# A change to a kernel

A Trainium2 kernel in raw Bass. Each change is traced through the code before it is run; then its result is given, and at the end why.

## The inputs

From the reference program:

~~~python
D_MODEL = 1024
BATCH = 1
SEQ = 512
DEPTH = 1
N_META = 16
N_HEADS = 8
HEAD_DIM = 128
ATTN_WIDTH = N_HEADS * HEAD_DIM
N_IDX_HEADS = 8
IDX_DIM = 64
TOPK_MAX = 256
CONV_WIDTH = D_MODEL
CONV_K = 3
D_FF = ((8 * D_MODEL // 3 + 255) // 256) * 256
Q_BLOCK = 128
EPS = 1e-6
IDX_SCALE = (N_IDX_HEADS ** -0.5) * (IDX_DIM ** -0.5)
_PROJ_SIZES = [ATTN_WIDTH, ATTN_WIDTH, ATTN_WIDTH,
               N_IDX_HEADS * IDX_DIM, IDX_DIM, N_IDX_HEADS,
               CONV_WIDTH, CONV_WIDTH, CONV_WIDTH,
               D_MODEL, D_MODEL]
PROJ_WIDTH = int(sum(_PROJ_SIZES))
PROJ_SPLITS = [int(s) for s in np.cumsum(_PROJ_SIZES)[:-1]]
CHUNK = 64
MIX = D_MODEL
W_LRU = MIX // 2
LRU_BLOCKS = 8
LRU_BW = W_LRU // LRU_BLOCKS
LRU_C = 8.0
CONV_A = 4
SB_HEADS = 4
SB_DH = MIX // 4 // SB_HEADS
SB_W = SB_HEADS * SB_DH
DF_HEADS = 4
DF_DV = MIX // 4 // DF_HEADS
DF_DQK = DF_DV // 2
DF_W = DF_HEADS * DF_DV
D_FF_2 = ((8 * D_MODEL // 3 + 255) // 256) * 256
CONV_FF = 3
def setup_inputs(seed=0):
    out = dict(first_inputs(seed))
    for name, value in second_inputs(seed + 1).items():
        if name != "x":
            out[name + "_2"] = value
    return out
def setup_inputs(seed=0):
    import zlib
    import numpy as np
    out = dict(_drawn_inputs(seed))
    spreads = {}
    factors = {'norm_ffn_g': 3.501,
     'norm1_g_2': 3.212,
     'conv_a_b_2': 8.476,
     'b_rgate_2': 35.903,
     'b_igate_2': 33.338,
     'lam_k1_2': 8.0,
     'subln_g_2': 28.665,
     'norm2_g_2': 11.413,
     'conv_ff_b_2': 23.593,
     'final_g_2': 22.953}
    for name, (base, spread) in spreads.items():
        noise = np.random.default_rng([zlib.crc32(name.encode()), seed]).standard_normal(out[name].shape)
        drawn = base * np.exp(spread * noise) if base else spread * noise
        out[name] = __import__('jax').numpy.asarray(drawn.astype(out[name].dtype))
    for name, factor in factors.items():
        out[name] = (out[name] * factor).astype(out[name].dtype)
    return out
~~~

## The kernel

This version passes the check below. Parts that the changes do not touch are left out, as marked.

~~~python
from contextlib import ExitStack
import numpy as np
import concourse.bass as bass
from concourse import mybir
F32 = mybir.dt.float32
F32R = mybir.dt.float32r
I32 = mybir.dt.int32
ALU = mybir.AluOpType
ACT = mybir.ActivationFunctionType
AX = mybir.AxisListType
P = 128
D = 1024
KC = D // P
T = 512
META = 16
N = T + META
HALF = N // 2
BANK = 512
QB = T // P
HEADS = 8
# ... lines 21 to 23 left out
ROUNDS = (TOPK + PADS) // 8
# ... lines 25 to 28 left out
FFC = FF // P
GROUPS = [(0, 8), (8, 8), (16, 6)]
# ... lines 31 to 38 left out
C_Q, C_K, C_V, C_QI, C_KI, C_CU, C_CB, C_CC, C_GA, C_GB = 0, 1024, 2048, 3072, 3584, 3656, 4680, 5704, 6728, 7752
# ... lines 40 to 45 left out
FIRST, COUNT, OWNER, LETGO = {}, {}, {}, {}
CREDIT = 2
_p, _n = 0, {"act": CREDIT, "dve": CREDIT}
for _name, _count, _owner in STAGES:
    FIRST[_name], COUNT[_name], OWNER[_name] = _p, _count, _owner
    LETGO[_name] = dict(_n)
    if _owner == "both":
        _n["dve"] += _count // 3
        _n["act"] += _count * 2 // 3
    else:
        _n[_owner] += _count
# ... lines 57 to 63 stand in the diff
SBW = [T - P * i for i in range(QB)]
SBO = [sum(SBW[:i]) for i in range(QB)]
SBT = sum(SBW)
SB_BANKS = [(0, SBO[0], SBW[0]), (1, SBO[1], SBW[1]), (2, SBO[2], SBW[2] + SBW[3])]
V_MIX, V_CW, V_FFN, V_FIN, V_N1, V_CAW, V_CAB, V_BR, V_BI, V_LAM, V_N2, V_FIN2, V_ROWS = 0, 8, 32, 40, 48, 56, 72, 76, 80, 84, 88, 96, 104
def two_blocks(nc, x, meta_tokens, norm_mix_g, w_in, w_attn_out, conv_w, w_conv_out, w_out, norm_ffn_g, w_gate,
# ... lines 70 to 72 left out
    with ExitStack() as ctx:
        def sem(name):
            return ctx.enter_context(nc.semaphore(name))
        top = [(nc.sbuf_base + 63) // 64 * 64]
        def region(nbytes):
            at = top[0]
            top[0] += (nbytes + 31) // 32 * 32
            return [at, top[0]]
        def place(reg, name, shape, dt=F32):
            nbytes = int(np.prod(shape[1:])) * 4
            t = nc.alloc_sbuf_tensor_at(name, shape, dt, offset=reg[0])
            reg[0] += (nbytes + 31) // 32 * 32
            assert reg[0] <= reg[1], (name, reg)
            return t
        def again(reg, start):
# ... lines 88 to 97 stand in the diff
        before = solo("before", [P, P])
        hide = solo("hide", [P, P])
        VEC = solo("VEC", [P, 3, P])
# ... lines 101 to 115 left out
        AH = place(r_a, "AH", [P, KC, N], F32R)
        AL = place(r_a, "AL", [P, KC, N], F32R)
# ... lines 118 to 127 left out
        KT = place(r_b, "KT", [P, HEADS, N])
        V = place(r_b, "V", [P, 5, D])
# ... lines 130 to 134 left out
        BH = place(rb3, "BH", [P, KC, T], F32R)
        BL = place(rb3, "BL", [P, KC, T], F32R)
# ... lines 137 to 150 left out
        GB = place(rx2, "GB", [P, KC, T])
# ... lines 152 to 158 left out
        H = place(ru2, "H", [P, KC, T])
# ... lines 160 to 169 left out
        HG = place(again(r_g, g0), "HG", [P, KC, T])
# ... lines 171 to 176 left out
        R = place(rs2, "R", [P, T])
# ... lines 178 to 190 left out
        PT = place(rt3, "PT", [P, 2, 5 * P])
# ... lines 192 to 195 left out
        T1 = place(rt4, "T1", [P, 4, T])
        T2 = place(rt4, "T2", [P, 2, T])
        rt9 = again(r_t, t0)
        RF = place(rt9, "RF", [P, T])
        SQB = place(rt9, "SQB", [P, 2, T])
        SSB = place(rt9, "SSB", [P, T])
        US = place(again(r_t, rt4[0]), "US", [P, 4, T])
        SQT = place(rt4, "SQT", [P, 2, T])
        SS = place(rt4, "SS", [P, T])
# ... lines 205 to 216 left out
        PJ = ctx.enter_context(nc.psum_tensor("PJ", [P, 2, 2, BANK], F32))
        PX = ctx.enter_context(nc.psum_tensor("PX", [P, 2, BANK], F32))
        PB = ctx.enter_context(nc.psum_tensor("PB", [P, 2, BANK], F32))
        PB6, PB7 = PB[:, 0, :], PB[:, 1, :]
        OUT_BANKS = [PJ[:, 0], PJ[:, 1], PX[:, :, :], PJ[:, 0]]
        INDEX_BANKS = [PX[:, :, :].rearrange("p a n -> p (a n)"), PB[:, :, :].rearrange("p a n -> p (a n)")]
        TURNED_Y, TAIL_P = PJ[:, 0, 1, :], PJ[:, 1, 1, :]
        SB_Z = [PX[:, 0, :], PX[:, 1, :], PB6]
        SB_TAIL = [PB7, PJ[:, 0, 1, :], PJ[:, 1, 1, :]]
        SB_OUT = PX[:, 0, :]
# ... lines 227 to 233 stand in the diff
        dve_seen, act_seen = sem("dve_seen"), sem("act_seen")
        panel_done = sem("panel_done")
        freed = {"act": sem("freed_act"), "dve": sem("freed_dve")}
# ... lines 237 to 248 left out
        LATE = ["ffn", "n1", "n2", "fin2"]
        ss_added = {n: sem(f"ss_added_{n}") for n in LATE}
# ... lines 251 to 253 left out
        a_hi, a_lo = sem("a_hi"), sem("a_lo")
        b_hi, b_lo = sem("b_hi"), sem("b_lo")
# ... lines 256 to 262 left out
        qs_ready, qk_done, logits_ready, max_ready = sem("qs_ready"), sem("qk_done"), sem("logits_ready"), sem("max_ready")
        exp_done, rinv_ready, p_turned, pt_ready = sem("exp_done"), sem("rinv_ready"), sem("p_turned"), sem("pt_ready")
        pv_done, ys_ready, y_turned, y_ready = sem("pv_done"), sem("ys_ready"), sem("y_turned"), sem("y_ready")
# ... lines 266 to 281 left out
        oc_sq, oc_root, oc_ready, oc_turned = sem("oc_sq"), sem("oc_root"), sem("oc_ready"), sem("oc_turned")
        hg_ready, out_ready_dve = sem("hg_ready"), sem("out_ready_dve")
        out_turned, out_ready, stored = sem("out_turned"), sem("out_ready"), sem("stored")
# ... lines 285 to 290 stand in the diff
            return ap.rearrange("p (a n) -> p a n", a=2) if w == N else ap
        A_USE, B_USE = {}, {}
        for _use, _pieces in ((A_USE, [("mix", KC), ("conv", KC), ("mixed", KC), ("act0", 8), ("act1", 8), ("act2", 6), ("n2", KC)]),
                              (B_USE, [("y", KC), ("ffn", KC), ("n1", KC), ("m2", 7), ("ff0", 8), ("ff1", 8), ("ff2", 6)])):
# ... lines 295 to 301 left out
        def _(sp):
# ... lines 303 to 306 left out
            def rows(at, tile, src, n):
# ... lines 308 to 320 left out
            rows(2 * FFC, 2, flat(conv_ff_b), 2 * FFC)
            sp.dma_start(GSUB[:], subln_g[0].partition_broadcast(P)).then_inc(small_loaded, 16)
            for n, v in enumerate((lam_q1, lam_k1, lam_q2, lam_k2)):
                sp.dma_start(LAMV[:, n, :], v[0].partition_broadcast(P)).then_inc(small_loaded, 16)
# ... lines 325 to 338 stand in the diff
                return lambda i, j: (wa if j % 2 == 0 else wb)[:, bass.ds(i * (2 * P) + ((ca if j % 2 == 0 else cb) + j // 2 * P), P)]
            def gate_up(name, wa, ca, wb, cb, g):
                c0, n = GROUPS[g]
                run(FIRST[name], n // 2, pairs(wa, ca + c0 * P, wb, cb + c0 * P))
            def down(name, w, g):
                c0, n = GROUPS[g]
                run(FIRST[name], 2, columns(w[c0 * P:(c0 + n) * P], 0))
# ... lines 346 to 359 stand in the diff
                    sp.wait_ge(h_stored, 16)
                    sp.wait_ge(a_lo, A_USE["conv"] + KC)
                    sp.dma_start(H[:], h_scratch).then_inc(h_loaded, 16)
            for g in range(3):
                gate_up(f"gu{g}", w_gate[0], 0, w_up[0], 0, g)
                down(f"dn{g}", w_down[0], g)
# ... lines 366 to 372 stand in the diff
            run(FIRST["sqk"], 1, columns(w2, 1024))
            two("sv", 1536)
            run(FIRST["wo2a"], 1, columns(w_out_2[0][0:D // 2], 0, 2 * P))
            run(FIRST["wo2b"], 1, columns(w_out_2[0][D // 2:D], 0, 2 * P))
# ... lines 377 to 379 left out
            for b in range(QB):
                sp.wait_ge((out_ready, out_ready_dve)[b % 2], b // 2 + 1)
                sp.dma_start(out[0, b * P:(b + 1) * P, :], OUT[:, b]).then_inc(stored, 16)
            sp.wait_ge(stored, 16 * QB)
        @block.gpsimd
        def _(pool):
# ... lines 386 to 392 left out
            pool.iota(DISTI[:], [[-1, T]], base=T - P, channel_multiplier=1).then_inc(consts_ready, 1)
            pool.affine_select(out=ident[:], in_=ident[:], compare_op=ALU.not_equal, fill=1.0, base=0,
                               pattern=[[-1, P]], channel_multiplier=1).then_inc(consts_ready, 1)
            pool.affine_select(out=tri[:], in_=ones[:], compare_op=ALU.is_ge, fill=0.0, base=0,
                               pattern=[[-1, P]], channel_multiplier=1).then_inc(consts_ready, 1)
            pool.affine_select(out=before[:], in_=ones[:], compare_op=ALU.is_gt, fill=0.0, base=0,
# ... lines 399 to 433 stand in the diff
                    for n, (w, a) in enumerate(parts):
                        if ready is not None and n == 0 and k == kc - 1:
                            pe.wait_ge(a_hi if ready[0] is a_lo else b_hi, ready[1] + k + 1)
                        elif ready is not None and (n == 0 or n == 2 and k == kc - 1):
                            pe.wait_ge(ready[0], ready[1] + k + 1)
# ... lines 439 to 466 stand in the diff
            a_wide = (AH[:, :, :], AL[:, :, :])
            a_x = (AH[:, :, META:N], AL[:, :, META:N])
            a_t = (AH[:, :, 0:T], AL[:, :, 0:T])
            b_t = (BH[:, :, :], BL[:, :, :])
# ... lines 471 to 488 left out
            mix = (a_lo, A_USE["mix"])
# ... lines 490 to 495 left out
            def index_product(n):
# ... lines 497 to 500 left out
                dst = INDEX_BANKS[n % 2]
                lhs = QI[r:r + 64, h // 2, b * P:(b + 1) * P]
                last = mm(dst[:, 0:min(EXT[b], BANK)], lhs, KI[r:r + 64, 0:min(EXT[b], BANK)], start=True, stop=True)
                if EXT[b] > BANK:
                    last = mm(dst[:, BANK:EXT[b]], lhs, KI[r:r + 64, BANK:EXT[b]], start=True, stop=True)
                last.then_inc(idx_done, 1)
# ... lines 507 to 513 stand in the diff
                    pe.wait_ge(wq_ready, 1)
                for n in range(h * per_half, (h + 1) * per_half):
                    index_product(n)
            stage("k", a_wide, mix, wide=True)
            pe.wait_ge(relu_done, QB * IDX_HEADS)
            def v_panel(par, c):
                panel("v", par, c, a_wide, mix, wide=True)
            def v_turn(par, c):
                pe.wait_ge(freed["act"], c + (LETGO["v"]["act"] + 1))
                pe.wait_ge(v_ready, c + 1)
# ... lines 524 to 537 stand in the diff
            enter("gates")
# ... lines 539 to 603 stand in the diff
                    pe.wait_ge(rg_tanh, 8)
                for t in range(QB):
# ... lines 606 to 662 left out
            def sb_logits(n):
# ... lines 664 to 668 left out
                for m, (i0, o, w) in enumerate(SB_BANKS):
                    for i in ((i0,) if m < 2 else (2, 3)):
                        at = SBO[i] - o
# ... lines 672 to 674 left out
            def sb_tails(n):
# ... lines 676 to 678 left out
                for m, (i0, o, w) in enumerate(SB_BANKS):
                    for i in ((i0,) if m < 2 else (2, 3)):
                        at = SBO[i] - o
# ... lines 682 to 687 left out
            def sb_out(n):
# ... lines 689 to 691 left out
                if n >= 1:
                    pe.wait_ge(b_lo, B_USE["m2"] + M2[f"sb{n - 1}"])
                for i in range(QB):
                    last = mm(SB_OUT[r:r + 64, i * P:T], V2[:, i, n * 64:(n + 1) * 64], Z[:, n % 2, SBO[i]:SBO[i] + SBW[i]],
                              start=i == 0, stop=True, skip_group_check=True)
                last.then_inc(sb_pv, 1)
# ... lines 698 to 704 stand in the diff
                    for n, (w, a) in enumerate(((WH, rows[0]), (WH, rows[1]), (WL, rows[0]))):
                        last = mm(banks[b], w[:, s, 2 * k + b, :], a[:, k, :], start=k == 0 and n == 0, stop=k == KC // 2 - 1 and n == 2)
                if b == 1:
                    last.then_inc(panel_done, 1)
            def lru_half(h):
                i, b = h // 2, h % 2
                if b == 0:
                    pe.wait_ge(freed["dve"], LETGO["wo2a"]["dve"] + i)
# ... lines 713 to 730 left out
            for n in range(4):
# ... lines 732 to 742 left out
                    sb_logits(n + 2)
                if n == 1:
# ... lines 745 to 759 stand in the diff
            last.then_inc(ss_summed["fin2"], 1)
            pe.wait_ge(hg_ready, KC)
# ... lines 762 to 768 left out
        def _(act):
# ... lines 770 to 794 left out
            def slot_of(name, i):
                return (FIRST[name] + i) % 2
            def after(name, at):
                act.wait_ge(panel_done, at + (FIRST[name] + 1))
# ... lines 799 to 828 left out
            def v_values(c):
                act.wait_ge(v_turned, c + 1)
                at = bass.ds(c * P, P)
# ... lines 832 to 848 left out
            NU = len(units)
# ... lines 850 to 901 left out
            def feed(norm_name, stage_name, gain, dst, hi, per=1):
                with act.Fori(0, KC // 2) as i:
                    for j in range(2):
                        c = i * 2 + j
                        if per == 1:
                            act.wait_ge(freed["dve"], c + (LETGO[stage_name]["dve"] + 1))
                        elif j == 0:
                            act.wait_ge(freed["dve"], i + (LETGO[stage_name]["dve"] + 1))
                        if dst is not None:
                            act.sem_inc(act_seen, 1)
                            go(chunk_of(dst, c), pick(H, c), ACT.Identity, bias=zero_t[:], scale=VEC[:, 0, bass.ds(c + gain, 1)]).then_inc(hi, 1)
                        act.wait_ge(ss_added[norm_name], c + 1)
                        act.sem_inc(act_seen, 1)
                        go(SQT[:, j], pick(H, c), ACT.Square).then_inc(sq_ready[norm_name], 1)
# ... lines 916 to 1028 left out
            for g, (c0, n) in enumerate(GROUPS):
                name = f"gv{g}"
                with act.Fori(0, n // 2) as i:
                    for j in range(2):
                        q = i * 2 + j
                        for m in range(2):
                            act.wait_ge(freed["dve"], i * 4 + (LETGO[name]["dve"] + 2 * j + m + 1))
                            act.sem_inc(act_seen, 1)
                            go(T1[:, 2 * j + m], US[:, 2 * j + m], ACT.Identity,
                               bias=VEC[:, 2, bass.ds(q + (2 * FFC + FFC * m + c0), 1)],
                               scale=VEC[:, 2, bass.ds(q + (FFC * m + c0), 1)]).then_inc(conv_base, 1)
# ... lines 1040 to 1048 left out
            for b in (0, 2):
                act.wait_ge(out_turned, b + 1)
                go(OUT[:, b], OUT_BANKS[b].rearrange("p a n -> p (a n)"), ACT.Identity, bias=zero_t[:],
                   scale=small[:, 116 + b:117 + b]).then_inc(out_ready, 1)
        @block.vector
        def _(dve):
            ts, tt, stt = nc.vector.tensor_scalar, nc.vector.tensor_tensor, nc.vector.scalar_tensor_tensor
# ... lines 1056 to 1070 left out
                    nc.vector.tensor_copy(SSM[:], SQ[:, 0]).then_inc(ms_added["mix"], 1)
# ... lines 1072 to 1087 left out
            def slot_of(name, i):
                return (FIRST[name] + i) % 2
            def after(name, at):
                dve.wait_ge(panel_done, at + (FIRST[name] + 1))
# ... lines 1092 to 1110 left out
            for b in range(QB):
                base = 2 * QB + b * 2 * ROUNDS
# ... lines 1113 to 1176 left out
            NU = len(units)
# ... lines 1178 to 1213 left out
            for k in range(KC):
                dve.wait_ge(a_hi, A_USE["conv"] + k + 1)
                tt(AL[:, k, 0:T], U[:, k, META:N], AH[:, k, 0:T].bitcast(F32), ALU.subtract).then_inc(a_lo, 1)
            for k in range(KC):
                dve.wait_ge(b_hi, B_USE["y"] + k + 1)
                tt(BL[:, k], QT[:, k], BH[:, k].bitcast(F32), ALU.subtract).then_inc(b_lo, 1)
# ... lines 1220 to 1236 stand in the diff
                    tt(AL[:, bass.ds(c, 1), 0:T].rearrange("p o n -> p (o n)"), gb,
                       AH[:, bass.ds(c, 1), 0:T].rearrange("p o n -> p (o n)").bitcast(F32), ALU.subtract).then_inc(a_lo, 1)
            def begin(norm_name):
                dve.sem_inc(ss_added[norm_name], 1)
                nc.vector.memset(SS[:], 0.0).then_inc(ss_added[norm_name], 1)
            def feed(norm_name, c, j, gain, hi_dst, lo_dst, hi, lo, use):
                if hi_dst is not None:
                    dve.wait_ge(hi, c + (use + 1))
                    stt(out=chunk_of(lo_dst, c), in0=pick(H, c), scalar=VEC[:, 0, bass.ds(c + gain, 1)], in1=chunk_of(hi_dst, c).bitcast(F32),
                        op0=ALU.mult, op1=ALU.subtract).then_inc(lo, 1)
                dve.wait_ge(sq_ready[norm_name], c + 1)
                dve.wait_ge(ss_added[norm_name], c + 2)
                tt(SS[:], SS[:], SQT[:, j], ALU.add).then_inc(ss_added[norm_name], 1)
# ... lines 1250 to 1265 stand in the diff
                dve.wait_ge(rstd_ready[name], 1)
            dve.wait_ge(h_loaded, 16)
            residual("wo", 0.5, ("ffn", V_FFN, BH, BL, b_hi, b_lo, B_USE["ffn"]))
            late_scale("ffn")
            for g, (c0, n) in enumerate(GROUPS):
                name = f"gu{g}"
                with dve.Fori(0, n // 2) as i:
                    for j in range(2):
# ... lines 1274 to 1284 stand in the diff
                        dve.wait_ge(freed["dve"], i * 4 + (LETGO[name]["dve"] + 2 * j + 2))
                        tt(T2[:, j], T1[:, j], T2[:, j], ALU.mult).then_inc(ff_step, 1)
                        dve.wait_ge(a_hi, q + (A_USE[f"act{g}"] + 1))
                        tt(chunk_of(AL, q), T2[:, j], chunk_of(AH, q).bitcast(F32), ALU.subtract).then_inc(a_lo, 1)
                if g < 2:
                    residual(f"dn{g}", 0.5)
            dve.wait_ge(a_lo, A_USE["act2"] + GROUPS[2][1])
# ... lines 1292 to 1310 stand in the diff
            tt(R[:], R[:], PX[:, 1, 0:T], ALU.add).then_inc(fin_ms, 1)
            dve.wait_ge(rt_ready["n1"], 1)
            nc.vector.reciprocal(R[:], ROOT[:]).then_inc(rstd_ready["n1"], 1)
# ... lines 1314 to 1320 stand in the diff
            step(nc.vector.reciprocal(RF[:], RF[:]))
            settled()
            for c in range(KC):
                step(stt(out=H[:, c], in0=H[:, c], scalar=VEC[:, 0, V_FIN + c:V_FIN + c + 1], in1=RF[:], op0=ALU.mult, op1=ALU.mult))
# ... lines 1325 to 1328 left out
            def df_step(u):
                if u < len(DF_UNITS):
# ... lines 1331 to 1337 left out
                    at = 48 + 2 * (u % 2)
# ... lines 1339 to 1344 left out
                if 1 <= u <= len(DF_UNITS):
                    v = u - 1
                    E = (DF_UNITS[v][1] + 1) * P
                    at = 2 * (v % 2)
# ... lines 1349 to 1475 left out
            with dve.Fori(0, COUNT["wo2b"] // 2) as i:
                for j in range(2):
                    after("wo2b", i * 2 + j)
                    h = H[:, bass.ds(i * 4 + 2 * j, 2), :]
                    tt(h, PJ[:, slot_of("wo2b", j)], h, ALU.add).then_inc(freed["dve"], 1)
# ... lines 1481 to 1483 left out
            for g, (c0, n) in enumerate(GROUPS):
                name = f"gv{g}"
                with dve.Fori(0, n // 2) as i:
                    for j in range(2):
                        q = i * 2 + j
# ... lines 1489 to 1495 stand in the diff
                                in1=t1[:, m, 1:T], op0=ALU.mult, op1=ALU.add).then_inc(conv_step, 1)
                            dve.wait_ge(conv_step, i * 4 + (24 + 2 * c0 + 2 * j + m + 1))
                            stt(out=t1[:, m, 2:T], in0=us[:, m, 0:T - 2], scalar=VEC[:, 1, bass.ds(q + (FFC * m + c0), 1)],
                                in1=t1[:, m, 2:T], op0=ALU.mult, op1=ALU.add).then_inc(taps_done, 1)
                        def low_part(j):
                            dve.wait_ge(b_hi, i * 2 + (j + B_USE[f"ff{g}"] + 1))
                            tt(pick(BL, i * 2 + j), T2[:, j], pick(BH, i * 2 + j).bitcast(F32), ALU.subtract).then_inc(b_lo, 1)
                        dve.wait_ge(b_lo, q + (B_USE[f"ff{g}"] - 1))
# ... lines 1504 to 1540 left out
~~~

## The check

Each version is built for the chip and then run in the instruction-level simulator with its race detector on. The run must end, and the outputs must be finite and agree with the reference within bounds. A version can fail by a data race, a semaphore race, a deadlock, NaN or inf, wrong values, a read of memory that it has not written, or a refusal by the build. The simulator fills memory that was never written with NaN and refuses most reads of bytes that still belong to an earlier tile.

## Change 1, to the kernel above

~~~diff
--- before.py
+++ after.py
@@ -57,7 +57,8 @@
     _p += _count
 PANELS = _p
 ORDER = [s[0] for s in STAGES]
-RAW_SLOTS, W_SLOTS = 4, 2
+SLOTS = 4
+FOUR_DEEP = {"co", "ao", "wo", "dqk"} | {f"{s}{g}" for s in ("gu", "dn", "gv", "ed") for g in range(3)}
 BESIDE = [(n, c) for n, k in (("xa", 4), ("ya", 4), ("sqk", 4), ("sv", 2)) for c in range(k)]
 DF_UNITS = [(n, b) for n in range(4) for b in range(QB)]
 EXT = [META + P * (b + 1) for b in range(QB)]
@@ -88,10 +89,11 @@
             return [start, reg[1]]
         def solo(name, shape, dt=F32):
             return place(region(int(np.prod(shape[1:])) * 4), name, shape, dt)
-        r_weights = region(4 * (RAW_SLOTS + 2 * W_SLOTS) * KC * P)
-        RAW = place(r_weights, "RAW", [P, RAW_SLOTS, KC, P])
-        WH = place(r_weights, "WH", [P, W_SLOTS, KC, P], F32R)
-        WL = place(r_weights, "WL", [P, W_SLOTS, KC, P], F32R)
+        r_weights = region(4 * 2 * SLOTS * KC * P)
+        w0 = r_weights[0]
+        RAW = place(r_weights, "RAW", [P, SLOTS, KC, P])
+        WH = place(r_weights, "WH", [P, SLOTS, KC, P], F32R)
+        WL = place(again(r_weights, w0), "WL", [P, SLOTS, KC, P], F32R)
         ident = solo("ident", [P, P])
         ones = solo("ones", [P, P])
         tri = solo("tri", [P, P])
@@ -227,7 +229,7 @@
         SIDE = [PJ[:, 0, 1, :], PJ[:, 1, 1, :]]
         PX_flat = PX[:, :, :].rearrange("p a n -> p (a n)")
         h_scratch = nc.dram_tensor("h_scratch", (P, KC, T), F32).ap()
-        raw_loaded = [sem(f"raw_loaded{i}") for i in range(RAW_SLOTS)]
+        raw_loaded = [sem(f"raw_loaded{i}") for i in range(SLOTS)]
         w_hi = sem("w_hi")
         w_ready = sem("w_ready")
         pool_seen = sem("pool_seen")
@@ -285,6 +287,9 @@
         block = ctx.enter_context(nc.Block())
         def pick(t, i):
             return t[:, bass.ds(i, 1)].rearrange("p o n -> p (o n)")
+        def bank_of(name, i):
+            p = FIRST[name] + i
+            return PJ[:, p % 2, p % 4 // 2 if name in FOUR_DEEP else 0, :]
         def chunk_of(t, i):
             return t[:, bass.ds(i, 1), 0:T].rearrange("p o n -> p (o n)")
         def cols(ap, w):
@@ -325,14 +330,14 @@
             sp.wait_ge(x_loaded[0], 16)
             def load(slot, src, free):
                 if free is not None:
-                    sp.wait_ge(w_ready, free)
+                    sp.wait_ge(panel_done, free)
                 k, b = src.shape[0] // P, src.shape[1] // P
                 sp.dma_start(RAW[:, slot, 0:k * b].rearrange("p (k b) c -> p k (b c)", b=b),
                              src.rearrange("(k p) c -> p k c", p=P)).then_inc(raw_loaded[slot], 16)
             def run(first, blocks, src):
                 with sp.Fori(0, blocks) as i:
-                    for j in range(RAW_SLOTS):
-                        load((first + j) % RAW_SLOTS, src(i, j), first - RAW_SLOTS + 1 + j + i * RAW_SLOTS)
+                    for j in range(SLOTS):
+                        load((first + j) % SLOTS, src(i, j), first - SLOTS + 1 + j + i * SLOTS)
             def columns(w, c0, width=P):
                 return lambda i, j: w[:, bass.ds(i * (4 * width) + (c0 + j * width), width)]
             def pairs(wa, ca, wb, cb):
@@ -346,14 +351,14 @@
             w1, w2 = w_in[0], w_in_2[0]
             load(0, w1[:, C_KI:C_KI + P], None)
             for p in range(1, 5):
-                load(p % RAW_SLOTS, w1[:, C_QI + (p - 1) * P:C_QI + p * P], p - RAW_SLOTS + 1 if p >= RAW_SLOTS else None)
+                load(p % SLOTS, w1[:, C_QI + (p - 1) * P:C_QI + p * P], p - SLOTS + 1 if p >= SLOTS else None)
             for name, c0 in (("q", C_Q), ("k", C_K), ("v", C_V), ("cu", C_CU), ("cc", C_CC)):
                 run(FIRST[name], 2, columns(w1, c0))
             with sp.Fori(0, 2) as i:
                 for j in range(12):
                     c0 = (C_CB, C_GA, C_GB)[j % 3]
-                    load((FIRST["gates"] + j) % RAW_SLOTS, w1[:, bass.ds(i * (4 * P) + (c0 + j // 3 * P), P)],
-                         FIRST["gates"] + j - RAW_SLOTS + 1 + i * 12)
+                    load((FIRST["gates"] + j) % SLOTS, w1[:, bass.ds(i * (4 * P) + (c0 + j // 3 * P), P)],
+                         FIRST["gates"] + j - SLOTS + 1 + i * 12)
             for name, w in (("co", w_conv_out), ("ao", w_attn_out), ("wo", w_out)):
                 run(FIRST[name], 2, columns(w[0], 0))
                 if name == "co":
@@ -366,7 +371,7 @@
             def two(name, c0):
                 for j in range(2):
                     p = FIRST[name] + j
-                    load(p % RAW_SLOTS, w2[:, c0 + j * P:c0 + (j + 1) * P], p - RAW_SLOTS + 1)
+                    load(p % SLOTS, w2[:, c0 + j * P:c0 + (j + 1) * P], p - SLOTS + 1)
             run(FIRST["dqk"], 1, columns(w2, 1792))
             two("dv", 2304)
             run(FIRST["xa"], 2, columns(w2, 0))
@@ -399,35 +404,36 @@
                                pattern=[[1, P]], channel_multiplier=-1).then_inc(consts_ready, 1)
             pool.affine_select(out=hide[:], in_=hide[:], compare_op=ALU.is_ge, fill=HIDDEN, base=0,
                                pattern=[[-1, P]], channel_multiplier=1).then_inc(consts_ready, 1)
-            def split(slot, w, loaded, used, p):
+            def split(slot, loaded, p):
                 pool.wait_ge(raw_loaded[slot], loaded)
-                if used is not None:
-                    pool.wait_ge(panel_done, used)
                 pool.sem_inc(pool_seen, 1)
-                nc.gpsimd.tensor_scalar(WH[:, w], RAW[:, slot], 1.0, 1.0, ALU.mult, ALU.mult).then_inc(w_hi, 1)
+                nc.gpsimd.tensor_scalar(WH[:, slot], RAW[:, slot], 1.0, 1.0, ALU.mult, ALU.mult).then_inc(w_hi, 1)
                 pool.wait_ge(w_hi, p + 1)
-                nc.gpsimd.tensor_tensor(WL[:, w], RAW[:, slot], WH[:, w].bitcast(F32), ALU.subtract).then_inc(w_ready, 1)
-            PEEL = 5
+                nc.gpsimd.tensor_tensor(WL[:, slot], RAW[:, slot], WH[:, slot].bitcast(F32), ALU.subtract).then_inc(w_ready, 1)
+            PEEL = PANELS % SLOTS + SLOTS
             for p in range(PEEL):
-                split(p % RAW_SLOTS, p % W_SLOTS, 16 * (p // RAW_SLOTS + 1), p - 1 if p >= 2 else None, p)
-            with pool.Fori(0, (PANELS - PEEL) // RAW_SLOTS) as i:
-                for j in range(RAW_SLOTS):
+                split(p % SLOTS, 16 * (p // SLOTS + 1), p)
+            with pool.Fori(0, (PANELS - PEEL) // SLOTS) as i:
+                for j in range(SLOTS):
                     p = PEEL + j
-                    split(p % RAW_SLOTS, p % W_SLOTS, i * 16 + 16 * (p // RAW_SLOTS + 1), i * RAW_SLOTS + (p - 1), i * RAW_SLOTS + p)
+                    split(p % SLOTS, i * 16 + 16 * (p // SLOTS + 1), i * SLOTS + p)
         @block.tensor
         def _(pe):
             mm = nc.tensor.matmul
             def slot_of(name, i):
                 return (FIRST[name] + i) % 2
-            def panel(name, i, at, rhs, ready, wide=False, rows=P, kc=KC, half=None, owner=None):
-                s = slot_of(name, i)
+            def weights_of(name, i):
+                return (FIRST[name] + i) % SLOTS
+            def panel(name, i, at, rhs, ready, wide=False, rows=P, kc=KC, ks=None, owner=None, fresh=False):
+                s, w_at = slot_of(name, i), weights_of(name, i)
                 rh, rl = rhs
-                ks = range(kc) if half is None else range(half * kc // 2, (half + 1) * kc // 2)
+                ks = range(kc) if ks is None else ks
                 if ks[0] == 0:
                     pe.wait_ge(w_ready, at + (FIRST[name] + 1))
                     who = owner or OWNER[name]
                     if owner is None:
-                        pe.wait_ge(freed[who], at + (LETGO[name][who] - 1))
+                        back = 3 if name in FOUR_DEEP and not fresh else 1
+                        pe.wait_ge(freed[who], at + (LETGO[name][who] - back))
                 parts = [(WH, rh), (WL, rh), (WH, rl)]
                 last = None
                 for k in ks:
@@ -439,28 +445,43 @@
                         st, sp_ = k == 0 and n == 0, k == kc - 1 and n == 2
                         if wide:
                             for h in range(2):
-                                last = mm(PJ[0:rows, s, h, 0:HALF], w[:, s, k, 0:rows], a[:, k, h * HALF:(h + 1) * HALF], start=st, stop=sp_)
+                                last = mm(PJ[0:rows, s, h, 0:HALF], w[:, w_at, k, 0:rows], a[:, k, h * HALF:(h + 1) * HALF], start=st, stop=sp_)
                         else:
-                            last = mm(PJ[0:rows, s, 0, 0:T], w[:, s, k, 0:rows], a[:, k, :], start=st, stop=sp_)
+                            last = mm(bank_of(name, i)[0:rows], w[:, w_at, k, 0:rows], a[:, k, :], start=st, stop=sp_)
                 if ks[-1] == kc - 1:
                     last.then_inc(panel_done, 1)
+            def halves(kc=KC):
+                return range(kc // 2), range(kc // 2, kc)
             def enter(name):
                 prev = ORDER[ORDER.index(name) - 1]
                 if OWNER[prev] != OWNER[name]:
                     for who in ("act", "dve"):
                         pe.wait_ge(freed[who], LETGO[name][who])
-            def stage(name, rhs, ready, lead=None, **kw):
+            def stage(name, rhs, ready, late=0, sums=None, kc=KC, **kw):
                 enter(name)
                 first = 0
-                if lead:
-                    panel(name, 0, 0, rhs, ready, half=0, **kw)
-                    lead()
-                    panel(name, 0, 0, rhs, ready, half=1, **kw)
-                    panel(name, 1, 1, rhs, ready, **kw)
-                    first = 1
-                with pe.Fori(0, COUNT[name] // 2 - first) as i:
-                    for j in range(2):
-                        panel(name, j, i * 2 + (2 * first + j), rhs, ready, **kw)
+                prev = ORDER[ORDER.index(name) - 1]
+                fresh = name in FOUR_DEEP and prev not in FOUR_DEEP and OWNER[prev] == OWNER[name]
+                if late:
+                    early, rest = range(kc - late), range(kc - late, kc)
+                    for p in range(2):
+                        panel(name, p, p, rhs, ready, kc=kc, ks=early, fresh=fresh, **kw)
+                    if sums:
+                        sums()
+                    for p in range(2):
+                        panel(name, p, p, rhs, ready, kc=kc, ks=rest, **kw)
+                    for p in range(2, SLOTS):
+                        panel(name, p, p, rhs, ready, kc=kc, **kw)
+                    first = SLOTS
+                turns = (COUNT[name] - first) // SLOTS
+                if turns == 1:
+                    for j in range(SLOTS):
+                        panel(name, first + j, first + j, rhs, ready, kc=kc, fresh=fresh and first == 0 and j < 2, **kw)
+                elif turns:
+                    assert not fresh or first
+                    with pe.Fori(0, turns) as i:
+                        for j in range(SLOTS):
+                            panel(name, j, i * SLOTS + (first + j), rhs, ready, kc=kc, **kw)
             def late_sum(name):
                 pe.wait_ge(ss_added[name], KC + 2)
                 mm(PX[:, 0, 0:T], ones[:], SS[:], start=True, stop=True).then_inc(ss_summed[name], 1)
@@ -507,7 +528,7 @@
             enter("q")
             per_half = QB * IDX_HEADS // (2 * COUNT["q"])
             for h in range(2 * COUNT["q"]):
-                panel("q", h // 2, h // 2, a_x, mix, half=h % 2)
+                panel("q", h // 2, h // 2, a_x, mix, ks=halves()[h % 2])
                 if h == 0:
                     pe.wait_ge(freed["act"], LETGO["q"]["act"])
                     pe.wait_ge(ki_twin, 16)
@@ -524,14 +545,10 @@
                 for t in range(4):
                     nc.tensor.transpose(PX[:, 0, t * P:(t + 1) * P], VTT[:, par, t * P:(t + 1) * P], ident[:])
                 nc.tensor.transpose(PX[0:META, 1, 0:P], VTT[:, par, T:N], ident[:]).then_inc(v_turned, 1)
-            v_panel(0, 0)
-            with pe.Fori(0, HEADS // 2 - 1) as i:
-                v_panel(1, i * 2 + 1)
-                v_turn(0, i * 2)
-                v_panel(0, i * 2 + 2)
-                v_turn(1, i * 2 + 1)
-            v_panel(1, HEADS - 1)
-            v_turn(0, HEADS - 2)
+            for c in range(HEADS):
+                v_panel(c, c)
+                if c >= 1:
+                    v_turn((c - 1) % 2, c - 1)
             v_turn(1, HEADS - 1)
             stage("cu", a_wide, mix, wide=True)
             stage("cc", a_wide, mix, wide=True)
@@ -539,65 +556,67 @@
             pe.wait_ge(v_ready, HEADS + 1)
             units = [(j, b) for j in range(2) for b in range(QB)]
             NU = len(units)
-            def qk(i, u):
+            def qk(i, r, u):
                 j, b = units[u]
-                pe.wait_ge(qs_ready, i * NU + (u + 1))
-                pe.wait_ge(logits_ready, i * NU + (u + 1))
-                head = KT[:, bass.ds(i * 2 + j, 1), :].rearrange("p o n -> p (o n)")
+                pe.wait_ge(qs_ready, i * (2 * NU) + (r * NU + u + 1))
+                pe.wait_ge(logits_ready, i * (2 * NU) + (r * NU + u + 1))
+                head = KT[:, bass.ds(i * 4 + (2 * r + j), 1), :].rearrange("p o n -> p (o n)")
                 last = mm(PX[:, 0, 0:min(EXT[b], BANK)], QS[:, u % 2], head[:, 0:min(EXT[b], BANK)], start=True, stop=True)
                 if EXT[b] > BANK:
                     last = mm(PX[:, 1, 0:EXT[b] - BANK], QS[:, u % 2], head[:, BANK:EXT[b]], start=True, stop=True)
                 last.then_inc(qk_done, 1)
-            def turn_p(i, u):
+            def turn_p(i, r, u):
                 j, b = units[u]
-                pe.wait_ge(exp_done, i * NU + (u + 1))
-                pe.wait_ge(pt_ready, i * NU + (u + 1))
+                pe.wait_ge(exp_done, i * (2 * NU) + (r * NU + u + 1))
+                pe.wait_ge(pt_ready, i * (2 * NU) + (r * NU + u + 1))
                 for t in range(b + 1):
                     nc.tensor.transpose(PB6[:, t * P:(t + 1) * P], LT[:, u % 2, t * P:(t + 1) * P], ident[:])
                 nc.tensor.transpose(TAIL_P[0:META, 0:P], LT[:, u % 2, (b + 1) * P:EXT[b]], ident[:]).then_inc(p_turned, 1)
-            def pv(i, u):
+            def pv(i, r, u):
                 j, b = units[u]
-                pe.wait_ge(pt_ready, i * NU + (u + 2))
-                pe.wait_ge(ys_ready, i * NU + (u + 1))
+                at = bass.ds(i * (4 * P) + (2 * r + j) * P, P)
+                pe.wait_ge(pt_ready, i * (2 * NU) + (r * NU + u + 2))
+                pe.wait_ge(ys_ready, i * (2 * NU) + (r * NU + u + 1))
                 for t in range(b + 1):
-                    mm(PB7[:, 0:P], PT[:, u % 2, t * P:(t + 1) * P], V[:, t, bass.ds((i * 2 + j) * P, P)], start=t == 0, stop=False)
-                mm(PB7[:, 0:P], PT[0:META, u % 2, 4 * P:5 * P], V[0:META, b + 1, bass.ds((i * 2 + j) * P, P)],
+                    mm(PB7[:, 0:P], PT[:, u % 2, t * P:(t + 1) * P], V[:, t, at], start=t == 0, stop=False)
+                mm(PB7[:, 0:P], PT[0:META, u % 2, 4 * P:5 * P], V[0:META, b + 1, at],
                    start=False, stop=True).then_inc(pv_done, 1)
-            def turn_y(i, u):
-                pe.wait_ge(ys_ready, i * NU + (u + 2))
-                pe.wait_ge(y_ready, i * NU + (u + 1))
+            def turn_y(i, r, u):
+                pe.wait_ge(ys_ready, i * (2 * NU) + (r * NU + u + 2))
+                pe.wait_ge(y_ready, i * (2 * NU) + (r * NU + u + 1))
                 nc.tensor.transpose(TURNED_Y[:, 0:P], YS[:, u % 2], ident[:]).then_inc(y_turned, 1)
-            with pe.Fori(0, 4) as i:
-                for half in range(12):
-                    j = half // 2
-                    if half % 2 == 0:
-                        who = "dve" if j % 3 == 2 else "act"
-                        base = LETGO["gates"]
-                        if who == "dve":
-                            pe.wait_ge(freed["dve"], i * 2 + (base["dve"] + j // 3 + 1))
-                        else:
-                            pe.wait_ge(freed["act"], i * 4 + (base["act"] + (0, 0, None, 1, 2)[j] - (1 if j == 0 else 0)))
-                    panel("gates", j, i * 6 + j, a_x, mix, half=half % 2, owner="here")
-                    if half - 3 >= 0 and half - 3 < NU:
-                        turn_y(i, half - 3)
-                    if half - 2 >= 0 and half - 2 < NU:
-                        pv(i, half - 2)
-                    if half - 1 >= 0 and half - 1 < NU:
-                        turn_p(i, half - 1)
-                    if half < NU:
-                        qk(i, half)
+            with pe.Fori(0, 2) as i:
+                for r in range(2):
+                    for half in range(12):
+                        j = half // 2
+                        if half % 2 == 0:
+                            who = "dve" if j % 3 == 2 else "act"
+                            base = LETGO["gates"]
+                            if who == "dve":
+                                pe.wait_ge(freed["dve"], i * 4 + (base["dve"] + 2 * r + j // 3 + 1))
+                            else:
+                                pe.wait_ge(freed["act"], i * 8 + (base["act"] + 4 * r + (0, 0, None, 1, 2)[j] - (1 if j == 0 else 0)))
+                        panel("gates", 6 * r + j, i * 12 + (6 * r + j), a_x, mix, ks=halves()[half % 2], owner="here")
+                        if half - 3 >= 0 and half - 3 < NU:
+                            turn_y(i, r, half - 3)
+                        if half - 2 >= 0 and half - 2 < NU:
+                            pv(i, r, half - 2)
+                        if half - 1 >= 0 and half - 1 < NU:
+                            turn_p(i, r, half - 1)
+                        if half < NU:
+                            qk(i, r, half)
             stage("co", a_t, (a_lo, A_USE["conv"]))
             stage("ao", b_t, (b_lo, B_USE["y"]))
-            stage("wo", a_t, (a_lo, A_USE["mixed"]))
+            stage("wo", a_t, (a_lo, A_USE["mixed"]), late=1)
             for g, (c0, n) in enumerate(GROUPS):
-                stage(f"gu{g}", b_t, (b_lo, B_USE["ffn"]), lead=(lambda: late_sum("ffn")) if g == 0 else None)
-                stage(f"dn{g}", a_t, (a_lo, A_USE[f"act{g}"]), kc=n)
+                stage(f"gu{g}", b_t, (b_lo, B_USE["ffn"]), late=g == 0, sums=lambda: late_sum("ffn"))
+                stage(f"dn{g}", a_t, (a_lo, A_USE[f"act{g}"]), late=1, kc=n)
             n1 = (b_lo, B_USE["n1"])
             def between_sums():
                 pe.wait_ge(ss_added["n1"], KC + 2)
                 mm(PX[:, 0, 0:T], ones[:], SS[:], start=True, stop=True)
                 mm(PX[:, 1, 0:T], ones[:], SSB[:], start=True, stop=True).then_inc(ss_summed["n1"], 1)
-            stage("dqk", b_t, n1, lead=between_sums)
+            stage("dqk", b_t, n1, late=1, sums=between_sums)
             def turn_values(j):
                 pe.wait_ge(freed["dve"], LETGO[("dv", "sv")[j // 2]]["dve"] + j % 2 + 1)
                 if j >= 2:
@@ -698,7 +717,7 @@
             lru_rows = (BH[:, 0:KC // 2, :], BL[:, 0:KC // 2, :])
             other_rows = (BH[:, KC // 2:KC, :], BL[:, KC // 2:KC, :])
             def pair_half(name, i, at, b, banks, rows):
-                s = slot_of(name, i)
+                s = weights_of(name, i)
                 if b == 0:
                     pe.wait_ge(w_ready, at + (FIRST[name] + 1))
                 for k in range(KC // 2):
@@ -745,15 +764,14 @@
                     pe.wait_ge(b_lo, B_USE["m2"] + M2["df1"])
             pe.wait_ge(b_lo, B_USE["m2"] + M2_PIECES)
             pe.wait_ge(freed["dve"], LETGO["wo2b"]["dve"])
-            with pe.Fori(0, COUNT["wo2b"] // 2) as i:
-                for j in range(2):
-                    slot = slot_of("wo2b", j)
-                    pe.wait_ge(freed["dve"], i * 2 + (LETGO["wo2b"]["dve"] - 1 + j))
-                    for b in range(2):
-                        pair_half("wo2b", j, i * 2 + j, b, (PJ[:, slot, 0, :], PJ[:, slot, 1, :]), other_rows)
+            for j in range(COUNT["wo2b"]):
+                slot = slot_of("wo2b", j)
+                pe.wait_ge(freed["dve"], LETGO["wo2b"]["dve"] - 1 + j)
+                for b in range(2):
+                    pair_half("wo2b", j, j, b, (PJ[:, slot, 0, :], PJ[:, slot, 1, :]), other_rows)
             for g, (c0, n) in enumerate(GROUPS):
-                stage(f"gv{g}", a_t, (a_lo, A_USE["n2"]), lead=(lambda: late_sum("n2")) if g == 0 else None)
-                stage(f"ed{g}", b_t, (b_lo, B_USE[f"ff{g}"]), kc=n)
+                stage(f"gv{g}", a_t, (a_lo, A_USE["n2"]), late=2 if g == 0 else 0, sums=lambda: late_sum("n2"))
+                stage(f"ed{g}", b_t, (b_lo, B_USE[f"ff{g}"]), late=1, kc=n)
             pe.wait_ge(ss_added["fin2"], KC + 2)
             for b in range(QB):
                 last = mm(PB6[:, b:b + 1], SS[:, b * P:(b + 1) * P], ones[:, 0:1], start=b == 0, stop=True, skip_group_check=True)
@@ -1220,17 +1238,17 @@
             dve.wait_ge(b_lo, B_USE["y"] + KC)
             nc.vector.memset(WR[:], 0.0).then_inc(wr_cleared, 1)
             step(nc.vector.memset(XA[:, :, 0:3], 0.0))
-            with dve.Fori(0, 4) as i:
-                for j in range(2):
-                    after("co", i * 2 + j)
-                    g = pick(GB, i * 2 + j)
-                    stt(out=g, in0=g, scalar=1.0, in1=PJ[:, slot_of("co", j), 0, :], op0=ALU.add, op1=ALU.mult).then_inc(freed["dve"], 1)
-            with dve.Fori(0, 4) as i:
-                for j in range(2):
-                    c = i * 2 + j
+            with dve.Fori(0, 2) as i:
+                for j in range(4):
+                    after("co", i * 4 + j)
+                    g = pick(GB, i * 4 + j)
+                    stt(out=g, in0=g, scalar=1.0, in1=bank_of("co", j), op0=ALU.add, op1=ALU.mult).then_inc(freed["dve"], 1)
+            with dve.Fori(0, 2) as i:
+                for j in range(4):
+                    c = i * 4 + j
                     after("ao", c)
                     ga, gb = pick(GA, c), pick(GB, c)
-                    stt(out=ga, in0=ga, scalar=1.0, in1=PJ[:, slot_of("ao", j), 0, :], op0=ALU.add, op1=ALU.mult).then_inc(freed["dve"], 1)
+                    stt(out=ga, in0=ga, scalar=1.0, in1=bank_of("ao", j), op0=ALU.add, op1=ALU.mult).then_inc(freed["dve"], 1)
                     dve.wait_ge(freed["dve"], c + (LETGO["ao"]["dve"] + 1))
                     tt(gb, ga, gb, ALU.add).then_inc(mixed_ready, 1)
                     dve.wait_ge(a_hi, c + (A_USE["mixed"] + 1))
@@ -1250,16 +1268,16 @@
             def residual(name, scale, to=None):
                 if to:
                     begin(to[0])
-                with dve.Fori(0, COUNT[name] // 2) as i:
-                    for j in range(2):
-                        after(name, i * 2 + j)
-                        h = pick(H, i * 2 + j)
-                        stt(out=h, in0=PJ[:, slot_of(name, j), 0, :], scalar=scale, in1=h, op0=ALU.mult, op1=ALU.add).then_inc(freed["dve"], 1)
+                with dve.Fori(0, COUNT[name] // 4) as i:
+                    for j in range(4):
+                        after(name, i * 4 + j)
+                        h = pick(H, i * 4 + j)
+                        stt(out=h, in0=bank_of(name, j), scalar=scale, in1=h, op0=ALU.mult, op1=ALU.add).then_inc(freed["dve"], 1)
                         if to:
-                            feed(to[0], i * 2 + j, j, *to[1:])
+                            feed(to[0], i * 4 + j, j % 2, *to[1:])
                         if to and to[0] == "fin2":
-                            dve.wait_ge(freed["dve"], i * 2 + (LETGO[name]["dve"] + j + 1))
-                            ts(pick(HG, i * 2 + j), h, VEC[:, 0, bass.ds(i * 2 + (V_FIN2 + j), 1)], None, ALU.mult).then_inc(hg_ready, 1)
+                            dve.wait_ge(freed["dve"], i * 4 + (LETGO[name]["dve"] + j + 1))
+                            ts(pick(HG, i * 4 + j), h, VEC[:, 0, bass.ds(i * 4 + (V_FIN2 + j), 1)], None, ALU.mult).then_inc(hg_ready, 1)
             def late_scale(name):
                 dve.wait_ge(rt_ready[name], 1)
                 nc.vector.reciprocal(R[:], ROOT[:]).then_inc(rstd_ready[name], 1)
@@ -1274,11 +1292,11 @@
                         q = i * 2 + j
                         after(name, i * 4 + 2 * j)
                         dve.wait_ge(a_lo, q + (A_USE[f"act{g}"] - 1))
-                        tt(T1[:, j], PJ[:, slot_of(name, 0), 0, :], R[:], ALU.mult).then_inc(freed["dve"], 1)
+                        tt(T1[:, j], bank_of(name, 2 * j), R[:], ALU.mult).then_inc(freed["dve"], 1)
                         dve.wait_ge(freed["dve"], i * 4 + (LETGO[name]["dve"] + 2 * j + 1))
                         dve.sem_inc(gate_scaled, 1)
                         after(name, i * 4 + (2 * j + 1))
-                        tt(T2[:, j], PJ[:, slot_of(name, 1), 0, :], R[:], ALU.mult).then_inc(freed["dve"], 1)
+                        tt(T2[:, j], bank_of(name, 2 * j + 1), R[:], ALU.mult).then_inc(freed["dve"], 1)
                         dve.wait_ge(tanh_ready, q + (c0 + 1))
                         stt(out=T1[:, j], in0=SG[:, j], scalar=1.0, in1=T1[:, j], op0=ALU.add, op1=ALU.mult).then_inc(silu_ready, 1)
                         dve.wait_ge(silu_ready, q + (c0 + 1))
@@ -1292,19 +1310,19 @@
             step(nc.vector.memset(SSB[:], 0.0))
             begin("n1")
             settled()
-            with dve.Fori(0, KC // 2) as i:
-                for j in range(2):
-                    c = i * 2 + j
+            with dve.Fori(0, KC // 4) as i:
+                for j in range(4):
+                    c = i * 4 + j
                     after("dn2", c)
                     h = pick(H, c)
-                    stt(out=h, in0=PJ[:, slot_of("dn2", j), 0, :], scalar=0.5, in1=h, op0=ALU.mult, op1=ALU.add).then_inc(freed["dve"], 1)
+                    stt(out=h, in0=bank_of("dn2", j), scalar=0.5, in1=h, op0=ALU.mult, op1=ALU.add).then_inc(freed["dve"], 1)
                     dve.wait_ge(b_hi, c + (B_USE["n1"] + 1))
                     stt(out=pick(BL, c), in0=h, scalar=GF1[:, bass.ds(c, 1)], in1=pick(BH, c).bitcast(F32),
                         op0=ALU.mult, op1=ALU.subtract).then_inc(b_lo, 1)
                     dve.wait_ge(sq_ready["n1"], c + 1)
                     dve.wait_ge(ss_added["n1"], c + 2)
-                    tt(SSB[:], SSB[:], SQB[:, j], ALU.add)
-                    tt(SS[:], SS[:], SQT[:, j], ALU.add).then_inc(ss_added["n1"], 1)
+                    tt(SSB[:], SSB[:], SQB[:, j % 2], ALU.add)
+                    tt(SS[:], SS[:], SQT[:, j % 2], ALU.add).then_inc(ss_added["n1"], 1)
             dve.wait_ge(ss_summed["n1"], 1)
             step(ts(R[:], PX[:, 0, 0:T], EPS, None, ALU.mult))
             settled()
@@ -1314,7 +1332,7 @@
             dve.wait_ge(rstd_ready["n1"], 1)
             def scaled(name, c, dst):
                 after(name, c)
-                tt(dst, PJ[:, slot_of(name, c), 0, :], R[:], ALU.mult).then_inc(freed["dve"], 1)
+                tt(dst, bank_of(name, c), R[:], ALU.mult).then_inc(freed["dve"], 1)
             for c in range(4):
                 scaled("dqk", c, DQK[:, c])
             dve.wait_ge(rt_ready["n1"], 2)
@@ -1489,7 +1507,7 @@
                         t1, us = T1[:, 2 * j:2 * j + 2], US[:, 2 * j:2 * j + 2]
                         def scale_product(m):
                             after(name, i * 4 + (2 * j + m))
-                            tt(us[:, m], PJ[:, slot_of(name, m), 0, :], R[:], ALU.mult).then_inc(freed["dve"], 1)
+                            tt(us[:, m], bank_of(name, 2 * j + m), R[:], ALU.mult).then_inc(freed["dve"], 1)
                         def earlier_taps(m):
                             dve.wait_ge(conv_base, i * 4 + (2 * c0 + 2 * j + m + 1))
                             stt(out=t1[:, m, 1:T], in0=us[:, m, 0:T - 1], scalar=VEC[:, 1, bass.ds(q + (2 * FFC + FFC * m + c0), 1)],
~~~

### Trace

1. The diff in order.
 - Constants: `SLOTS = 4` and the set `FOUR_DEEP`.
 - SBUF: `WH` has four slots, and `WL` has four slots placed at `w0`, over `RAW`.
 - `raw_loaded` keeps four semaphores, and `bank_of` chooses among four `PJ` banks.
 - SP: `load` waits on `panel_done` instead of `w_ready`.
 - Pool: `split` drops its `panel_done` wait, and `PEEL` is computed.
 - PE: `panel` gets `weights_of`, `ks`, `fresh` and `back`; `stage` gets `late`, `sums` and turns of four.
 - PE: the v loop is unrolled, gates become 2 x 2 trips, `pair_half` takes four weight slots, and wo2b is unrolled.
 - DVE: co, ao, residual, gu, dn2, dqk and gv read `bank_of`; three of these loops go by four.

2. Space and overlay. Old region: 4*(4+4)*8*128 = 32768 bytes. New region: 4*2*4*8*128 = 32768. `RAW` takes 0..16383, `WH` takes 16384..32767, and `again(r_weights, w0)` puts `WL` at 0..16383. `w0` is saved before `place` moves the list. Slot s of `WL` is exactly slot s of `RAW`, so no slot spills into another.

3. Does the overlay race? For panel p the pool waits `raw_loaded`, writes `WH` from `RAW`, waits `w_hi >= p+1`, then writes `WL = RAW - WH` elementwise at the same addresses. The `w_hi` wait orders the first read before the overwrite, and it also covers the Trainium skill's warning that consecutive Pool instructions do not order the Q7 cores. Each element is an input of its own output, with equal access patterns, so the in-place subtraction is sound.

4. Can SP overwrite `WL` while PE reads it? The load for p waits `panel_done >= p-3`, which means panels 0..p-4 are complete. For p=4 the value is 1: panel 0, on slot 0, is done. For p=256 it is 253. The increment sits on the last matmul, and the skill says matmuls complete in program order. PE also waited for `w_ready`, so the pool's write precedes the new DMA.

5. `split` lost its own wait before writing `WH`. Is PE still reading it? The chain is panel p-4 done, SP wait, DMA, `raw_loaded`, pool. That carries the removed ordering. Only one load per slot is in flight, so partial counts of two DMAs never mix in one semaphore.

6. Groups with n=6 load only chunks 0..5, while `split` treats all eight. Chunks 6 and 7 hold the earlier `WL` residue, which is finite and written. PE uses `kc=6` and never reads them. It closes.

7. Panel numbering. Index panels 5; q, k, v 24; cu, cc 16; gates 24; co begins at 69. The order gives gu0 93, dn0 109, gu1 117, dn1 133, gu2 141, dn2 153, dqk 161, dv 165, xa 167, wo2a 181, wo2b 185, gv0 189, ed0 205, gv1 213, ed1 229, gv2 237, ed2 249, end 257. `PEEL` = 1+4 = 5, and 252/4 = 63 trips. Every four-deep stage starts at 1 mod 4, and each looped trip of SP, Pool and PE advances by 4 or 12, so slots and banks agree on every trip.

8. Banks. Residues 1, 2, 3, 0 map to (1,0), (0,1), (1,1), (0,0). `back = 3` asks for LETGO+at-3, meaning panel at-4 has been released. At gu0 panel 0 the last three wo panels may be unread: 90 (0,1), 91 (1,1), 92 (0,0). Panel 93 writes (1,0), which is distinct. A middle panel, at=8, waits LETGO+5, so panels 0..4 are released.

9. co enters from gates, where `TURNED_Y` is (0,1) and `TAIL_P` is (1,1). Are their last reads finished? `enter` waits both freed counts. Panel 69 then writes (1,0) and needs all eight `a_lo` conv increments; DVE issues those after its attention work, each behind `a_hi`. Panel 70, the first to write (0,1), follows those waits. The skill gives VectorE and ScalarE strict FIFO queues. The y evacuation lines are left out; the printed structure closes the order for work preceding those increments.

10. gv0 follows wo2b, which fills both banks of a slot. Panel 188 uses slot 0. gv0 panel 0 at (1,0) waits LETGO-1, so 187 is released. Panel 1 at (0,1) uses `fresh` and waits LETGO, so 188 is released. Panel 2 at (1,1) is already covered. `turns` is 3 with `first = 4`, so the assertion holds.

11. dqk to dv goes back to two banks. dv panel 165 at (1,0) waits LETGO-1, so at most 164 at (0,0) is unread; 166 at (0,0) waits LETGO. It closes. The PE call that issues dv is left out; `stage` with a count of 2 would now emit no panel, but no printed line shows such a call.

12. Split panels under `late`. Panels 0 and 1 run k up to kc-2 (kc-3 for gv0) in different banks, then finish. `start` occurs only at k=0 and the two banks differ, so neither clears the other's bits. Later parts skip the entry waits, already made. `late=True` acts as 1 and `late=False` leaves the plain path. `sums` waits for `ss_added` KC+2, which needs only previous-stage panels, so no cycle forms. dqk panel 3 waits LETGO; dn2 is wholly consumed before DVE awaits the sums.

13. Does SP's later load condition close a cycle? After co's loads SP waits for `a_lo` conv+8, produced independently of ao. With two split panels in flight four slots suffice. Panel p needs only the load that waits for p-4. No cycle appears.

14. Gates by new trip: old i becomes 2i+r. freed dve is 4i+2r, freed act 8i+4r, unit counts i*16+8r+u+1, and the head is 4i+2r+j. The last trip, i=1 r=1 j=1, gives head 7. Slot parity is kept, since 6r is even. The v order v0, v1, t0, ..., v7, t6, t7 is unchanged, and the index c now selects the right one of four weight slots.

15. DVE reads. residual runs two trips of four, c = 0..7; `SQT[:, j % 2]` matches ACT's parity of c. HG waits LETGO+c+1. gu reads 2j and 2j+1, gv reads 2j+m, in trips of four panels: residues 1, 2, 3, 0, as PE wrote them. T=512 equals `BANK`, so the unsliced bank is the same shape.

16. The heaviest new access is the load into `RAW` over a `WL` slot PE has read; `sp.wait_ge(panel_done, free)` closes it. The next is four-deep bank reuse, closed by `back`, `fresh` and `enter`. The remaining doubt lies in unprinted callers such as dv's. The forecast is a pass.

Verdict before the run: it passes the check (chance of passing: 80 in 100).

### Result

The version read memory that it had not written, or went out of bounds.

~~~text
RuntimeError: Attempt to read data for sbuf tensor RAW_49 (id: 6) accessed memory that's potentially conflicting with
  - WL_51 (line 84, 
~~~

## Trying a fix

The message refuses a read of `RAW`, because bytes of it belong to `WL`; "line 84" is printed beside `WL_51`, and the message is cut before it names the reading instruction. `down` loads n*P rows, so `dn2` and `ed2` fill chunks 0..5 of `RAW`. `split` reads `RAW[:, slot]`, all eight. For panel 153 on slot 1, chunks 6 and 7 were last written as `WL` by panel 149. Change 1 set this off by placing `WL` at `w0`; before, these chunks kept older `RAW` bytes. Step 6 saw the residue but accepted it for being finite, though ownership also counts. The pool must split only loaded chunks in both stages. Loading eight chunks instead would run past `w_down`'s 22 chunks. The other printed loads fill eight.

~~~diff
--- before.py
+++ after.py
@@ -405,17 +405,22 @@
             pool.affine_select(out=hide[:], in_=hide[:], compare_op=ALU.is_ge, fill=HIDDEN, base=0,
                                pattern=[[-1, P]], channel_multiplier=1).then_inc(consts_ready, 1)
-            def split(slot, loaded, p):
+            def split(slot, loaded, p, kc=KC):
                 pool.wait_ge(raw_loaded[slot], loaded)
                 pool.sem_inc(pool_seen, 1)
-                nc.gpsimd.tensor_scalar(WH[:, slot], RAW[:, slot], 1.0, 1.0, ALU.mult, ALU.mult).then_inc(w_hi, 1)
+                nc.gpsimd.tensor_scalar(WH[:, slot, 0:kc], RAW[:, slot, 0:kc], 1.0, 1.0, ALU.mult, ALU.mult).then_inc(w_hi, 1)
                 pool.wait_ge(w_hi, p + 1)
-                nc.gpsimd.tensor_tensor(WL[:, slot], RAW[:, slot], WH[:, slot].bitcast(F32), ALU.subtract).then_inc(w_ready, 1)
+                nc.gpsimd.tensor_tensor(WL[:, slot, 0:kc], RAW[:, slot, 0:kc], WH[:, slot, 0:kc].bitcast(F32), ALU.subtract).then_inc(w_ready, 1)
             PEEL = PANELS % SLOTS + SLOTS
             for p in range(PEEL):
                 split(p % SLOTS, 16 * (p // SLOTS + 1), p)
-            with pool.Fori(0, (PANELS - PEEL) // SLOTS) as i:
-                for j in range(SLOTS):
-                    p = PEEL + j
-                    split(p % SLOTS, i * 16 + 16 * (p // SLOTS + 1), i * SLOTS + p)
+            begun = PEEL
+            for name in ("dn2", "ed2"):
+                for end, kc in ((FIRST[name], KC), (FIRST[name] + COUNT[name], GROUPS[2][1])):
+                    assert (end - begun) % SLOTS == 0
+                    with pool.Fori(0, (end - begun) // SLOTS) as i:
+                        for j in range(SLOTS):
+                            p = begun + j
+                            split(p % SLOTS, i * 16 + 16 * (p // SLOTS + 1), i * SLOTS + p, kc)
+                    begun = end
         @block.tensor
         def _(pe):
~~~

The pool loop becomes four loops of 37, 2, 22 and 2 trips: 63 in all, over panels 5..256. Starts 5, 153, 161 and 249 are 1 mod 4, so slots and load counts hold; panel 153 waits for 39 loads. PE reads only six chunks in both stages, and the next full load reclaims chunks 6 and 7. No space is added. The risk is a later fault in bank reuse or a left-out caller, which the refusal may have hidden. Chance of passing: 80 in 100.

The patched version passed the check.

The pass bears out the cause: the refused read is gone, and the doubts about bank reuse and left-out callers did not show in this run; the patched version was not run on a chip. The patch cures the read itself, adds no wait and gives up nothing of the change. "the next full load reclaims chunks 6 and 7" holds after `dn2` only, since no load follows `ed2`, whose last panel is 256.

## Why change 1 failed

The deciding rule is stated with the check: most reads of bytes that still belong to an earlier tile are refused, and here whatever their value. After every split a slot's bytes belong to `WL`, so the next load must take back all that the pool then reads under the name `RAW`. In the kernel before the change `RAW` had its own bytes, and a short load left only older `RAW` data behind it.

By the code a chip's results would be unharmed, since PE reads `range(kc)` with `kc=n` and full panels after `dn2` rewrite chunks 6 and 7. Only the checker objects; no chip run shows it.

The trace in hindsight. Step 6 stood on the fault and dismissed it: "Chunks 6 and 7 hold the earlier `WL` residue, which is finite and written." It assumed that being written under any name is enough, and that PE never using the result excuses the pool's read. The step's own sentence named the tile that owned the bytes.

Step 2 checked only that slots do not spill, and step 3 only the order within one panel. Step 16 then ranked SP's load as the riskiest access, although the partial load under a full read was riskier. Step 9 leaned on "the printed structure" for evacuations it had not seen, which is an unproved closure rather than a shown error.

Step 1 miscounts: four DVE loops now go by four, those of co, ao, `residual` and dn2, not three; nothing rests on it. The panel numbers of step 7, the bank residues and the 32768-byte sums recount correctly, and the loop bounds of the patched version rest on those panel numbers.

To carry over. When a change lays one tensor over another, compare for every load shape, the shortest included, the bytes rewritten under the new name with the bytes then read under it. A discarded result does not excuse the read to this checker.
